# A change to a kernel

A Trainium2 kernel in raw Bass. Each change is traced through the code before it is run; then its result is given, and at the end why.

## The inputs

From the reference program:

~~~python
D_MODEL = 1024
BATCH = 1
SEQ = 128
DEPTH = 2
DEC_BATCH = 1
DEC_SEQ = 512
PAST_LEN = 128
GRID_W = 64
HEAD_DIM = 64
NA_HEADS = 4
NA_WIN_ROWS = 8
NA_WIN_COLS = 16
NA_QCOLS = 16
NA_KCOLS = 32
POOL_GROUPS = 4
POOL_GW = 64
POOL_WINDOWS = (2, 4, 8, 16)
MLA_HEADS = 4
MLA_Q_RANK = 256
MLA_KV_RANK = 128
MLA_NOPE = 64
MLA_ROPE = 32
MLA_V = 64
SWA_HEADS = 4
SWA_KV_HEADS = 2
SWA_WINDOW = 128
SWA_BLOCK = 128
D_FF = 4 * D_MODEL
Q_BLOCK = 128
ROPE_THETA = 10000.0
EPS = 1e-6
NEG = -1e30
IN_SIZES = (NA_HEADS * HEAD_DIM, NA_HEADS * HEAD_DIM, NA_HEADS * HEAD_DIM,
            POOL_GROUPS * POOL_GW,
            MLA_Q_RANK, MLA_KV_RANK, MLA_ROPE,
            SWA_HEADS * HEAD_DIM, SWA_KV_HEADS * HEAD_DIM, SWA_KV_HEADS * HEAD_DIM)
IN_COLS = sum(IN_SIZES)
MIX_WIDTH = NA_HEADS * HEAD_DIM + POOL_GROUPS * POOL_GW + MLA_HEADS * MLA_V + SWA_HEADS * HEAD_DIM
kernel_name = 'hybrid_dit_parallel_heads_step'
~~~

The reference program's inputs, by name, type and shape:

~~~text
x_prompt: float32 [1, 128, 1024]
x_sample: float32 [1, 512, 1024]
cache_na_k: float32 [1, 2, 128, 4, 64]
cache_na_v: float32 [1, 2, 128, 4, 64]
cache_mla_ckv: float32 [1, 2, 128, 128]
cache_mla_kpe: float32 [1, 2, 128, 32]
cache_swa_k: float32 [1, 2, 128, 2, 64]
cache_swa_v: float32 [1, 2, 128, 2, 64]
c: float32 [1, 1024]
c_ctx: float32 [1024]
norm1: float32 [2, 1024]
norm2: float32 [2, 1024]
w_ada: float32 [2, 1024, 6144]
b_ada: float32 [2, 6144]
w_in: float32 [2, 1024, 1952]
w_out: float32 [2, 1024, 1024]
na_q_norm: float32 [2, 64]
na_k_norm: float32 [2, 64]
na_rpb: float32 [2, 4, 15, 31]
pool_w: float32 [2, 4, 64, 64]
pool_scale: float32 [2, 256]
mla_q_a_norm: float32 [2, 256]
mla_w_uq: float32 [2, 256, 384]
mla_kv_norm: float32 [2, 128]
mla_w_ukv: float32 [2, 128, 512]
mla_q_norm: float32 [2, 96]
mla_k_norm: float32 [2, 96]
swa_q_norm: float32 [2, 64]
swa_k_norm: float32 [2, 64]
swa_sink: float32 [2, 4]
mlp_w1: float32 [2, 1024, 4096]
mlp_w2: float32 [2, 4096, 1024]
~~~

## The kernel

This version passes the check below. Parts that the changes do not touch are left out, as marked.

~~~python
from contextlib import ExitStack
import numpy as np
import concourse.bass as bass
from concourse import mybir
ALU = mybir.AluOpType
ACT = mybir.ActivationFunctionType
AX_X = mybir.AxisListType.X
F32 = mybir.dt.float32
F32R = mybir.dt.float32r
P = 128
D = 1024
KC = D // P
DEPTH = 2
# ... lines 14 to 16 left out
HALF = NTOK // 2
# ... lines 18 to 20 left out
D_FF = 4 * D
# ... lines 22 to 27 left out
KV_RANK, Q_RANK, NOPE, ROPE, DV = 128, 256, 64, 32, 64
QK = NOPE + ROPE
SCALE = HD ** -0.5
SCALE_C = QK ** -0.5
COLS = {"naq": 0, "nak": 256, "nav": 512, "pool": 768, "cq": 1024, "ckv": 1280, "swq": 1440, "swkv": 1696}
KPE = 1408
UW = 256
# ... lines 35 to 41 stand in the diff
SHIFT1, SCALE1, GATE1, SHIFT2, SCALE2, GATE2 = (8 * i for i in range(6))
ADA_GROUPS = 12
EARLY = 4
GAINS = {"na_q_norm": 64, "na_k_norm": 64, "swa_q_norm": 64, "swa_k_norm": 64, "mla_q_a_norm": 256,
         "mla_q_norm": 96, "mla_k_norm": 96, "mla_kv_norm": 128, "swa_sink": 4}
GAIN_AT = dict(zip(GAINS, np.cumsum([0, *GAINS.values()])[:-1].tolist()))
NGAIN = sum(GAINS.values())
def weight_units():
    out = []
    for l in range(DEPTH):
        out += [(l, n) for n in ("cq", "ckv", "up", "naq", "nak", "nav", "swq", "swkv", "pool")]
        out += [(l, "wo", j) for j in range(D // UW)]
# ... lines 54 to 59 left out
def psum_steps():
    proj, trans, acc = [], [], []
    trans += [("x", c, "act") for c in range(KC)] + [("vec", l, "act") for l in range(DEPTH)]
    for l in range(DEPTH):
# ... lines 64 to 70 left out
        acc += [(l, "wo", d, "dve") for d in range(KC)] + [(l, "sum2", "dve")]
# ... lines 72 to 76 left out
def keys_of(kind, block):
    if block is None:
        return 1
    return {"C": 5, "A": 3, "D": 3 if block in (0, 3) else 4}[kind]
# ... lines 81 to 83 left out
        self.at = {s[:-1]: i for i, s in enumerate(steps)}
# ... lines 85 to 87 left out
class Linked:
    def __init__(self, eng, own):
        self.eng, self.own, self.count = eng, own, {}
    def __call__(self, ins, sem=None):
        sem = self.own if sem is None else sem
# ... lines 93 to 95 left out
        self.eng.wait_ge(sem, self.count[key])
def hybrid_kernel(nc, a, o):
# ... lines 98 to 101 left out
    trans_ix, acc_ix = Index(trans), Index(acc)
    pairs = [(l, *p) for l in range(DEPTH) for kind in "CAD" for p in attention_pairs(kind)]
    pair_at = {p: i for i, p in enumerate(pairs)}
    def signals(i, h=1):
        before = sum(2 if p[1] == "C" else 1 for p in pairs[:i])
        return before + (h + 1 if pairs[i][1] == "C" else 1)
    xupd = []
    for l in range(DEPTH):
        xupd += [(l, "wo", d) for d in range(KC)] + [(l, "y", g, d) for g in range(GROUPS) for d in range(KC)]
# ... lines 111 to 113 left out
    def at(name, off, shape, dt=F32):
        size = int(np.prod(shape[1:]))
        assert off + size <= room, (name, off + size, room)
        return nc.alloc_sbuf_tensor_at(name, shape, dt, offset=base + 4 * off)
    top = [0]
    def sb(name, shape, dt=F32):
        size = (int(np.prod(shape[1:])) + 7) // 8 * 8
        top[0] += size
        return at(name, top[0] - size, shape, dt)
    xT = sb("xT", [P, KC, NTOK])
    h_hi = sb("h_hi", [P, KC, NTOK], F32R)
    h_lo = sb("h_lo", [P, KC, NTOK], F32R)
# ... lines 126 to 132 stand in the diff
    ones = sb("ones", [P, P])
    gains = sb("gains", [P, NGAIN])
    rope_d = sb("rope_d", [P, 2, 4, HD])
    rope_c = sb("rope_c", [P, 2, 4, ROPE])
    band = sb("band", [P, 2, P])
    col_mask = sb("col_mask", [P, 3, KCOLS])
    mod = sb("mod", [P, 2, 48, 2])
    vcol = sb("vcol", [P, DEPTH, NVEC])
    cond = sb("cond", [P, KC, 32])
    pool_w = sb("pool_w", [P, 2, P])
    cache_in = sb("cache_in", [P, 128 + 32 + 256 + 128])
    acol = sb("acol", [P, KC, 2])
    cexp = sb("cexp", [P, 16])
    hstat = sb("hstat", [P, 24])
    mx = sb("mx", [P, 2, 2])
    nb = sb("nb", [P, 2, 2])
    lsum = sb("lsum", [P, 2, 2])
    rinv = sb("rinv", [P, 2, 2])
    sink_e = sb("sink_e", [P, 2, 2])
    A0 = top[0]
# ... lines 153 to 159 stand in the diff
    z_sq = at("z_sq", A0 + 11520, [P, 2, NTOK])
    sq = at("sq", A0 + 12800, [P, 2, NTOK])
    xr = at("xr", A0 + 14080, [P, 2, NTOK])
    hf = at("hf", A0 + 15360, [P, 2, NTOK])
    rstd = at("rstd", A0 + 12160, [P, NTOK])
    c_q = at("c_q", A0, [P, 4, NTOK])
    c_k = at("c_k", A0 + 2560, [P, 4, NTOK + PAST])
    c_v = at("c_v", A0 + 5632, [P, NT + 1, 256])
    T0 = A0 + 7168
# ... lines 169 to 181 left out
    a_q = at("a_q", A0, [P, 4, NTOK])
    a_k = at("a_k", A0 + 2560, [P, 2, NTOK + PAST])
    a_v = at("a_v", A0 + 4096, [P, NCB, 2, 256])
    a_vx = at("a_vx", A0 + 6144, [P, 2, 256])
    a_bias = at("a_bias", A0 + 6656, [P, 8, 4, 48])
    d_q = at("d_q", A0 + 8192, [P, 4, NTOK])
    d_k = at("d_k", A0 + 10752, [P, NTOK + PAST])
    d_v = at("d_v", A0 + 11520, [P, NT + 1, P])
    T1 = A0 + 12288
# ... lines 191 to 202 left out
    ada_row = at("ada_row", A0 + 16704, [P, 512])
    y_out = at("y_out", A0, [P, 2, D])
    ctx = ExitStack()
    with ctx:
        ps = ctx.enter_context(nc.psum_tensor("ps", [P, 4096], F32))
        rpb_pad = nc.dram_tensor("rpb_pad", (DEPTH, 60, 64), F32).ap()
        nav_rows = nc.dram_tensor("nav_rows", (DEPTH, LAT, 256), F32).ap()
        def sem(name):
            return ctx.enter_context(nc.semaphore(name))
# ... lines 212 to 219 stand in the diff
        pool_ready = [sem("pool_ready0"), sem("pool_ready1")]
        rinv_ready = sem("rinv_ready")
        out_st0, out_st1, out_ckv = sem("out_st0"), sem("out_st1"), sem("out_ckv")
        out_y = [sem("out_y0"), sem("out_y1")]
        consts_set, pads_set = sem("consts_set"), sem("pads_set")
        pool_chain = sem("pool_chain")
        xr_ready, dv_ready = sem("xr_ready"), sem("dv_ready")
        t_done, p_done, m_done, y_done = sem("t_done"), sem("p_done"), sem("m_done"), sem("y_done")
        ada_used, ada_turned = sem("ada_used"), sem("ada_turned")
        scored, turned, pv_done = sem("scored"), sem("turned"), sem("pv_done")
# ... lines 230 to 236 left out
        w_lo_ready, t_dve, m_dve, y_read = sem("w_lo_ready"), sem("t_dve"), sem("m_dve"), sem("y_read")
# ... lines 238 to 244 left out
        def bank(b, n=512):
            return ps[:, 512 * b:512 * b + n]
        def trans_view(i, width):
            b = 2 if i % 2 == 0 else 6
            return ps[:, 512 * b:512 * b + width]
# ... lines 250 to 256 left out
        def acc_view(i):
            b = acc_banks(i)
            return ps[:, 512 * b:512 * b + 1024].rearrange("p (a n) -> p a n", a=2)[:, :, 0:HALF]
# ... lines 260 to 266 left out
        def wait_unit_done(eng, n):
            u = units[n]
            l, kind = u[0], u[1]
            if kind in ("w1", "w2"):
                g, j = u[2], u[3]
                if kind == "w1":
                    eng.wait_ge(m_done, acc_ix.at[(l, "z", g, 2 * j + 1)] + 1)
                else:
                    eng.wait_ge(y_done, (l * GROUPS + g) * KC + 4 * j + 4)
            elif kind == "wo":
                eng.wait_ge(m_done, acc_ix.at[(l, "wo", 2 * u[2] + 1)] + 1)
            elif kind == "pool":
                eng.wait_ge(m_done, acc_ix.at[(l, "pool", 1)] + 1)
            elif kind == "up":
                eng.wait_ge(p_done, proj_at[(l, "ukv", NT)] + 1)
            else:
                eng.wait_ge(p_done, proj_at[(l, kind, NT - 1)] + 1)
# ... lines 284 to 315 left out
        def mixed_at(l, pair):
            kind, b, hp = pair
            chunk = {"C": 4, "A": 0, "D": 6}[kind] + hp
# ... lines 319 to 325 left out
        def scores(i, pair):
            kind, b, _ = pair
            n = keys_of(kind, b) * P
            if kind == "C":
                return ps[:, 0:2048].rearrange("p (h n) -> p h n", h=2)[:, :, 0:n]
            off = 1024 * (i % 2)
            return ps[:, off:off + 1024].rearrange("p (h n) -> p h n", h=2)[:, :, 0:n]
        def probs(i, pair):
            kind, b, _ = pair
            return (pr_c if kind == "C" else pr_a)[:, i % 2, :, 0:keys_of(kind, b) * P]
# ... lines 336 to 348 stand in the diff
        def ada_banks(first):
            return (6, 6) if first % 48 == 32 else (4, 5)
        def ada_ticks_of(first):
            return ONE_BANK if first % 48 == 32 else TWO_BANKS
        def ada_unit_place(u):
            return u // 48, u % 48
        def window_sums(do, eng, l, c, s0, s1, rc):
            x = pool_in[:, c, :]
            do(eng.tensor_tensor(s0[:, 1:SEG], x[:, 0:SEG - 1], x[:, 1:SEG], ALU.add))
            do(eng.tensor_tensor(s1[:, 2:SEG - 1], s0[:, 1:SEG - 2], s0[:, 3:SEG], ALU.add))
            if c:
                do(eng.tensor_tensor(s0[:, 4:SEG - 3], s1[:, 2:SEG - 5], s1[:, 6:SEG - 1], ALU.add))
                do(eng.tensor_tensor(s1[:, 8:SEG - 7], s0[:, 4:SEG - 11], s0[:, 12:SEG - 3], ALU.add))
            eng.wait_ge(rc_dma[c], 16 * (l + 1))
            e = slice(PAD, SEG - PAD)
            do(eng.tensor_tensor(s0[0:64, e], s0[0:64, e], rc[0:64, e], ALU.mult))
            do(eng.tensor_tensor(s0[64:128, e], s1[64:128, e], rc[64:128, e], ALU.mult))
            do(eng.tensor_tensor(x[:, e], s0[:, e], x[:, e], ALU.subtract), pool_ready[c])
        block = ctx.enter_context(nc.Block())
        @block.sync
        def _(sp):
            def row(ap, n):
                return ap.rearrange("(r c) -> r c", r=n)
            def load_weights(n):
                if n >= len(units):
                    return
                if n >= 2:
                    sp.wait_ge(w_lo_ready, n - 1)
# ... lines 377 to 379 left out
                if kind == "up":
                    sp.dma_start(dst[:, 0:768].rearrange("p (k c) -> p k c", k=2),
                                 a["mla_w_uq"][l].rearrange("(k p) c -> p k c", p=P)).then_inc(w_dma[n % 2], 16)
                    sp.dma_start(dst[:, 768:1280], a["mla_w_ukv"][l]).then_inc(w_dma[n % 2], 16)
                    return
                if kind == "w2":
                    g, j = u[2], u[3]
                    src = a["mlp_w2"][l, 512 * g:512 * g + 512, 512 * j:512 * j + 512]
                    sp.dma_start(dst.rearrange("p (k c) -> p k c", k=GC),
                                 src.rearrange("(k p) c -> p k c", p=P)).then_inc(w_dma[n % 2], 16)
                    return
                if kind == "wo":
                    src = a["w_out"][l, :, UW * u[2]:UW * u[2] + UW]
                elif kind == "w1":
                    c = 512 * u[2] + UW * u[3]
                    src = a["mlp_w1"][l, :, c:c + UW]
                else:
                    src = a["w_in"][l, :, COLS[kind]:COLS[kind] + UW]
# ... lines 398 to 429 stand in the diff
                    sp.wait_ge(st_normed, norm_at(l - 1, "swkv") + 1)
                    sp.wait_ge(t_done, trans_ix.at[(l - 1, "swk", 0)] + 1)
                    sp.wait_ge(p_normed, pair_at[(l - 1, "D", 3, 1)] + 1)
                    sp.wait_ge(m_done, acc_ix.at[(l - 1, "mix", 1)] + 1)
                for name, w in GAINS.items():
                    sp.dma_start(gains[:, GAIN_AT[name]:GAIN_AT[name] + w],
                                 a[name][l].unsqueeze(0).broadcast_to([P, w])).then_inc(gain_dma, 16)
                sp.dma_start(cache_in[:, 0:128], a["cache_mla_ckv"][0, l]).then_inc(cache_dma, 16)
                sp.dma_start(cache_in[:, 128:160], a["cache_mla_kpe"][0, l]).then_inc(cache_dma, 16)
                sp.dma_start(cache_in[:, 160:416], a["cache_na_k"][0, l].rearrange("t h d -> t (h d)")).then_inc(cache_dma, 16)
                sp.dma_start(cache_in[:, 416:544], a["cache_swa_k"][0, l].rearrange("t h d -> t (h d)")).then_inc(cache_dma, 16)
                sp.wait_ge(consts_set, 1)
                for g in range(4):
# ... lines 443 to 451 stand in the diff
                sp.dma_start(a_vx[:, 1, :], a["cache_na_v"][0, l].rearrange("t h d -> t (h d)")).then_inc(ad_cache_dma, 16)
                sp.dma_start(d_v[:, NT, :], a["cache_swa_v"][0, l].rearrange("t h d -> t (h d)")).then_inc(ad_cache_dma, 16)
                sp.wait_ge(rpb_dma, 32 * DEPTH)
                for r in range(ROWS):
                    src = bass.AP(rpb_pad.tensor, offset=(60 * l + 4 * r) * 64, ap=[[1, QC], [64, 32], [1, 48]])
                    sp.dma_start(a_bias[QC * r:QC * r + QC, :, :, :].rearrange("p r h c -> p (r h) c"), src)\
# ... lines 458 to 468 stand in the diff
                sp.wait_ge(t_act, trans_ix.last_reader(trans_ix.at[("out", t)])[1])
                dst = o["y_prompt"][0] if t == 0 else o["y_sample"][0, P * (t - 1):P * t]
                sp.dma_start(dst, y_out[:, t % 2, :]).then_inc(out_y[t % 2], 16)
            sp.wait_ge(out_y[0], 16 * 3)
            sp.wait_ge(out_y[1], 16 * 2)
            sp.wait_ge(out_ckv, 32 * DEPTH)
            sp.wait_ge(out_st0, 48 * DEPTH)
            sp.wait_ge(out_st1, 16 * DEPTH)
        @block.gpsimd
        def _(pool):
# ... lines 479 to 481 left out
            do(pool.memset(cond[:, :, :], 0.0))
# ... lines 483 to 486 left out
            for l in range(DEPTH):
                pool.dma_start(rpb_in[:, l, 16:47], a["na_rpb"][l].rearrange("r h c -> (r h) c")).then_inc(rpb_dma, 16)
            pool.wait_ge(rpb_dma, 16 * DEPTH)
            for l in range(DEPTH):
                pool.dma_start(rpb_pad[l], rpb_in[:, l, :]).then_inc(rpb_dma, 16)
            pool.wait_ge(rpb_dma, 32 * DEPTH)
            def scale_x(nrm):
                pool.wait_ge(rstd_ready, nrm + 1)
                for c in range(KC):
                    if c >= 2:
                        pool.wait_ge(hf_ready, KC * nrm + c - 1)
                    do(pool.tensor_tensor(xr[:, c % 2, :], xT[:, c, :], rstd[:, :], ALU.mult), xr_ready)
            def normalise(l, kinds):
                for pair in [p for kind in kinds for p in attention_pairs(kind)]:
                    i = pair_at[(l, *pair)]
# ... lines 502 to 505 left out
            for l in range(DEPTH):
                scale_x(2 * l)
                normalise(l, "C")
                pool.wait_ge(pv_done, pair_at[(l, "C", 3, 1)] + 1)
# ... lines 510 to 520 left out
                pool.wait_ge(m_act, acc_ix.last_reader(acc_ix.at[(l, "pool", 0)])[1])
                pool.wait_ge(m_done, acc_ix.at[(l, "pool", 1)] + 1)
# ... lines 523 to 526 left out
        def _(act):
# ... lines 528 to 541 left out
            def ada_tick(first, k):
                unit = ada_ticks_of(first)[k][1]
                if unit and unit[1] % 4 == 3:
                    u = first + unit[1]
                    act.wait_ge(ada_used, u + 1)
                    if u >= 4:
                        act.wait_ge(ada_turned, u // 4)
                    copy(ada_row[:, :], bank(ada_banks(first)[0]), ada_rows)
            def ada_ticks(first, ks):
                for k in ks:
                    ada_tick(first, k)
            def squares(nrm, x_ready):
                for c in range(KC):
                    x_ready(c)
                    if c >= 2:
                        act.wait_ge(sum_used, (KC - 1) * nrm + c - 1)
                    do(nc.scalar.activation(sq[:, c % 2, :], xT[:, c, :], ACT.Square), sq_ready)
                l, name = nrm // 2, ("sum1", "sum2")[nrm % 2]
                act.wait_ge(m_dve, acc_ix.last_reader(acc_ix.at[(l, name)])[1])
                do(nc.scalar.activation(rstd[:, :], rstd[:, :], ACT.Sqrt), sqrt_ready)
            def h_halves(nrm, chunks=range(KC)):
                for c in chunks:
                    act.wait_ge(hf_ready, KC * nrm + c + 1)
# ... lines 565 to 610 left out
            def attention(l, kind_list):
                todo = [(pair_at[(l, *p)], p) for kind in kind_list for p in attention_pairs(kind)]
                def exps(i, pair):
# ... lines 614 to 618 left out
                    if kind == "D":
# ... lines 620 to 626 left out
                def take_turned(i, pair):
                    act.wait_ge(turned, i + 1)
                    if i >= 2:
                        act.wait_ge(pv_done, i - 1)
                    dst, n = probs_t(i, pair), keys_of(pair[0], pair[1])
                    w = min(n, 4) * P
                    src = ps[:, 2048:3072].rearrange("p (h n) -> p h n", h=2)[:, :, 0:w]
                    if n == 5:
                        copy(dst[:, :, 0:w], src)
                        copy(dst[:, :, w:w + P], ps[:, 3072:3072 + 2 * P].rearrange("p (h n) -> p h n", h=2), pt_ready)
                    else:
                        copy(dst[:, :, 0:w], src, pt_ready)
                def take_out(i, pair):
                    act.wait_ge(pv_done, i + 1)
# ... lines 641 to 654 left out
            for l in range(DEPTH):
                act.wait_ge(t_done, KC + l + 1)
                copy(vcol[:, l, :], trans_view(KC + l, NVEC), t_act)
            do(nc.scalar.activation(cexp[:, :], vcol[:, 0, R_C:NVEC], ACT.Exp, scale=-1.0), cond_exp)
            squares(0, lambda c: None)
            split_hi(0)
            ada_ticks(0, range(18))
            for l in range(DEPTH):
                U = 45 * l
# ... lines 664 to 670 stand in the diff
                        split_hi(U + n + 1)
                    for t in range(tiles):
                        evacuate(l, name, t, dst(t), cols)
                        if t == 1 and root_of:
                            root(l, root_of)
                unit(0, "cq", lambda t: cq_st[:, t, :], 256)
                square(l, "cq")
                unit(1, "ckv", lambda t: ckv_st[:, t, :], 160, "cq")
                square(l, "ckv")
# ... lines 680 to 686 stand in the diff
                act.wait_ge(out_ckv, 32 * (l + 1))
                act.wait_ge(kpe_copied, l + 1)
                unit(2, "uq", lambda t: q_st[:, t, :], 4 * QK)
# ... lines 690 to 700 stand in the diff
                unit(3, "naq", lambda t: st[:, 0, t, :], 256)
                square(l, "naq")
                unit(4, "nak", lambda t: st[:, 1, t, :], 256, "naq")
                square(l, "nak")
                turn(l, "naq", 0)
                turn(l, "naq", 1)
                unit(5, "nav", lambda t: st[:, 0, t, :], 256, "nak")
# ... lines 708 to 732 left out
                act.wait_ge(m_done, acc_ix.at[(l, "pool", 1)] + 1)
# ... lines 734 to 736 left out
                for c in range(2):
                    i = acc_ix.at[(l, "pool", c)]
                    act.wait_ge(m_done, i + 1)
# ... lines 740 to 744 left out
                ada_ticks(48 * l + 32, range(5))
                for c in range(2):
                    i = acc_ix.at[(l, "mix", c)]
                    act.wait_ge(m_done, i + 1)
                    copy(h_hi[:, 2 + c, :].rearrange("p (a n) -> p a n", a=2), acc_view(i), mixp_hi,
                         scale=vcol[:, l, R_PS + c:R_PS + c + 1])
                attention(l, "AD")
# ... lines 752 to 765 stand in the diff
                    if u[1] == "w1":
                        g = u[2]
                        gg = l * GROUPS + g
                        for c in (2 * u[3], 2 * u[3] + 1):
                            zi = gg * GC + c
                            i = acc_ix.at[(l, "z", g, c)]
                            act.wait_ge(m_done, i + 1)
# ... lines 773 to 780 left out
            for t in range(NT):
# ... lines 782 to 785 left out
                copy(y_out[:, t % 2, :], trans_view(i, D), t_act)
        @block.vector
        def _(dve):
# ... lines 789 to 799 left out
            def ada_tick(first, k):
                turned = ada_ticks_of(first)[k][0]
                if turned:
                    u = first + 4 * turned[1]
                    l, c = ada_unit_place(u)
                    dve.wait_ge(ada_turned, u // 4 + 1)
                    m = mod[:, l % 2, c:c + 4, :]
                    do(V.tensor_reduce(m, bank(ada_banks(first)[1]).rearrange("p (c j m) -> p c m j", c=4, j=4)[:, :, 0:2, :],
# ... lines 808 to 810 left out
            def ada_ticks(first, ks):
                for k in ks:
                    ada_tick(first, k)
            def mean(nrm):
                l, which = nrm // 2, nrm % 2
                i = acc_ix.at[(l, ("sum1", "sum2")[which])]
                dve.wait_ge(m_done, i + 1)
                do(V.tensor_scalar(rstd[:, :].rearrange("p (a n) -> p a n", a=2), acc_view(i), 1.0 / D, EPS,
# ... lines 819 to 825 stand in the diff
                gain = vcol[:, l, (R_N1, R_N2)[which]:(R_N1, R_N2)[which] + KC].unsqueeze(2).broadcast_to([P, KC, 2])
                do(V.scalar_tensor_tensor(acol[:, :, :], mod[:, l % 2, sc:sc + KC, :], 1.0, gain, ALU.add, ALU.mult))
                def lo(c):
# ... lines 829 to 834 stand in the diff
                                           mod[:, l % 2, sh + c, m:m + 1], ALU.mult, ALU.add), hf_ready if m else None)
                    if c:
                        lo(c - 1)
                lo(KC - 1)
            def rope(x, tab, tmp):
                do(V.tensor_tensor(tmp[:, 0], x, tab[:, 0], ALU.mult))
                def quarters(v, s):
# ... lines 842 to 845 left out
            def norm(l, n):
# ... lines 847 to 864 left out
                last = n in ("cq", "ckv", "naq", "nak")
                do(V.tensor_tensor(x, x, row.broadcast_to(shape), ALU.mult), st_normed if last else None)
                if last:
# ... lines 868 to 893 left out
            def attention(l, kind_list):
                todo = [(pair_at[(l, *p)], p) for kind in kind_list for p in attention_pairs(kind)]
                def maxima(i, pair):
# ... lines 897 to 916 left out
                    if kind == "D" and b is not None:
# ... lines 918 to 930 left out
                def reciprocals(i, pair):
                    dve.wait_ge(exp_done, signals(i))
                    if pair[0] == "D":
# ... lines 934 to 948 left out
            def add_gated(d, gate, v, sem):
                x = xT[:, d, :]
                for m, dst, src in ((0, x[:, 0:CTX], v[:, 0, 0:CTX]), (1, x[:, CTX:HALF], v[:, 0, CTX:HALF]),
                                    (1, x[:, HALF:NTOK], v[:, 1, :])):
                    last = dst.shape[1] == HALF
                    do(V.scalar_tensor_tensor(dst, src, gate[:, m:m + 1], dst, ALU.mult, ALU.add),
                       sem if last else None)
# ... lines 956 to 959 left out
            do(V.tensor_tensor(cond[:, :, 0:2].rearrange("p k m -> p m k"),
                               vcol[:, 0, R_C:NVEC].rearrange("p (m k) -> p m k", m=2),
                               cexp[:, :].rearrange("p (m k) -> p m k", m=2), ALU.mult), cond_ready)
            do(V.memset(hstat[:, :], 1.0))
            mean(0)
            split_lo(0)
            ada_ticks(0, range(18))
            dve.wait_ge(const_dma, 64)
            for l in range(DEPTH):
                U = 45 * l
# ... lines 970 to 976 stand in the diff
                split_lo(U + 1)
                split_lo(U + 2)
                norm(l, "cq")
# ... lines 980 to 986 stand in the diff
                do(V.tensor_copy(k_st[:, NT, :, NOPE:QK],
# ... lines 988 to 996 stand in the diff
                norm(l, "naq")
                split_lo(U + 6)
                norm(l, "nak")
                split_lo(U + 7)
                split_lo(U + 8)
                norm(l, "swq")
                norm(l, "swkv")
                split_lo(U + 9)
                dve.wait_ge(m_act, acc_ix.last_reader(acc_ix.at[(l, "pool", 1)])[1])
                window_sums(do, dve, l, 1, pool_s[:, 0, :], pool_s[:, 1, :], pool_rc)
                ada_ticks(48 * l + 32, range(5))
                for c in range(2):
                    i = acc_ix.at[(l, "mix", c)]
# ... lines 1010 to 1013 left out
                                              ALU.mult, ALU.subtract), m_dve)
                dve.wait_ge(bias_dma, 16 * ROWS * (l + 1))
                attention(l, "AD")
                for j in range(4):
                    split_lo(U + 9 + j + 1)
                    for d in (2 * j, 2 * j + 1):
                        i = acc_ix.at[(l, "wo", d)]
# ... lines 1021 to 1029 stand in the diff
                    g = u[2]
                    gg = l * GROUPS + g
                    if u[1] == "w1":
                        for c in (2 * u[3], 2 * u[3] + 1):
                            dve.wait_ge(m_act, acc_ix.last_reader(acc_ix.at[(l, "z", g, c)])[1])
                            do(V.tensor_tensor(z_sq[:, c % 2, :], z_relu[:, c % 2, :], z_relu[:, c % 2, :],
                                               ALU.mult), z_sq_ready)
                            dve.wait_ge(z_hi_ready, gg * GC + c + 1)
# ... lines 1038 to 1040 left out
                    else:
                        for d in range(4 * u[3], 4 * u[3] + 4):
                            dve.wait_ge(y_done, gg * KC + d + 1)
                            b = 4 + 2 * (d % 2)
                            v = ps[:, 512 * b:512 * b + 1024].rearrange("p (a n) -> p a n", a=2)[:, :, 0:HALF]
                            add_gated(d, mod[:, l % 2, GATE2 + d, :], v, y_read)
        @block.tensor
        def _(pe):
            M = nc.tensor
            did = {"p": 0, "t": 0, "m": 0, "y": 0, "ada": 0, "pair": 0}
            def quiet():
                if did["p"]:
                    pe.wait_ge(p_read, did["p"])
                for n, ix, by_act, by_dve in (("t", trans_ix, t_act, t_dve), ("m", acc_ix, m_act, m_dve)):
# ... lines 1055 to 1068 left out
            def transpose_step(key, pieces):
# ... lines 1070 to 1074 left out
                for src, c in pieces:
                    last = M.transpose(v[0:src.shape[1], c:c + src.shape[0]], src,
                                       ident[0:src.shape[0], 0:src.shape[0]])
                last.then_inc(t_done, 1)
                did["t"] += 1
            def begin_acc(key):
                i = acc_ix.at[key]
                assert i == did["m"], (key, i, did)
                before = [j for j in range(i) if acc_banks(j) == acc_banks(i)]
                if before:
                    wait_read(acc_ix, before[-1], m_act, m_dve)
                did["m"] += 1
                return acc_view(i)
            def three(out, w_pair, x_pair, first, last):
                w, wl = w_pair
                x, xl = x_pair
                for n, (lhs, rhs) in enumerate(((w, x), (w, xl), (wl, x))):
                    for a_ in range(2):
                        ins = M.matmul(out[:, a_, :], lhs, rhs[:, HALF * a_:HALF * a_ + HALF],
                                       start=first and n == 0, stop=last and n == 2)
                return ins
            def ada_tick(first, k):
                turned, unit = ada_ticks_of(first)[k]
                b_acc, b_turn = ada_banks(first)
                if turned:
                    q = first // 4 + turned[1]
# ... lines 1101 to 1103 left out
                    for j in range(4):
                        last = M.transpose(bank(b_turn)[:, P * j:P * j + P], ada_row[:, P * j:P * j + P], ident[:, :])
                    last.then_inc(ada_turned, 1)
                if unit:
                    u = first + unit[1]
                    wait_ada(pe, u)
                    if u % 4 == 0 and u:
# ... lines 1111 to 1121 stand in the diff
                for k in ks:
                    ada_tick(first, k)
            def sums(l, which):
                nrm = 2 * l + (which == "sum2")
                out = begin_acc((l, which))
                for c in range(KC):
                    pe.wait_ge(sq_ready, KC * nrm + c + 1)
                    for a_ in range(2):
                        last = M.matmul(out[:, a_, :], ones[:, :], sq[:, c % 2, HALF * a_:HALF * a_ + HALF],
                                        start=c == 0, stop=c == KC - 1)
                    last.then_inc(sum_used if c < KC - 1 else m_done, 1)
            def project(l, n, name, tiles=NT, wait_h=None):
                s = n % 2
                pe.wait_ge(w_lo_ready, n + 1)
                for t in range(tiles):
# ... lines 1137 to 1151 left out
                    for k in range(kk):
                        if wait_h is not None and t == 0:
                            pe.wait_ge(h_lo_ready, wait_h + k + 1)
                        for q, (p, r) in enumerate(((0, 0), (1, 0), (0, 1))):
                            last = M.matmul(bank(i % 2)[:, 0:cols], x[p][:, k, :], w[r][:, k, :],
                                            start=k == 0 and q == 0, stop=k == kk - 1 and q == 2)
                    last.then_inc(p_done, 1)
                    did["p"] += 1
            def attention(l, kind_list):
                todo = [(pair_at[(l, *p)], p) for kind in kind_list for p in attention_pairs(kind)]
                def score(i, pair):
# ... lines 1163 to 1166 left out
                    for h in range(2):
# ... lines 1168 to 1188 left out
                        for n, (c, rhs) in enumerate(keys):
# ... lines 1190 to 1193 left out
                            last = M.matmul(dst, lhs, rhs, start=True, stop=True, skip_group_check=True)
                        if h or kind == "C":
                            last.then_inc(scored, 1)
                def turn(i, pair):
# ... lines 1198 to 1200 left out
                    for h in range(2):
                        for j in range(keys_of(pair[0], pair[1])):
                            c = 2048 + 512 * h + P * j if j < 4 else 3072 + P * h
                            last = M.transpose(ps[:, c:c + P], probs(i, pair)[:, h, P * j:P * j + P], ident[:, :])
                    last.then_inc(turned, 1)
                def values(i, pair):
# ... lines 1207 to 1211 left out
                    for j in range(n):
                        for h in range(2):
# ... lines 1214 to 1223 left out
                            last = M.matmul(ps[64 * h:64 * h + 64, 3584:3584 + P], v,
                                            probs_t(i, pair)[:, h, P * j:P * j + P], start=j == 0, stop=j == n - 1)
                    last.then_inc(pv_done, 1)
# ... lines 1227 to 1240 left out
            pe.wait_ge(vec_dma, 16 * 6 * DEPTH)
            for l in range(DEPTH):
                transpose_step(("vec", l), [(vec_in[0:NVEC, l, :], 0)])
            sums(0, "sum1")
            pe.wait_ge(cond_ready, 1)
            ada_ticks(0, range(18))
            for l in range(DEPTH):
                U = 45 * l
                quiet()
                if l:
# ... lines 1251 to 1263 stand in the diff
                               + [(cache_in[:, 0:P], NTOK)])
                pe.wait_ge(t_dve, 3 * l + 2)
# ... lines 1266 to 1276 stand in the diff
                quiet()
                attention(l, "C")
                quiet()
                project(l, U + 3, "naq")
                project(l, U + 4, "nak")
                pe.wait_ge(st_normed, norm_at(l, "naq") + 1)
                for hp in range(2):
# ... lines 1284 to 1296 left out
                for c in range(2):
                    out = begin_acc((l, "pool", c))
                    w = [x[:, (U + 8) % 2, :].rearrange("p (k c) -> p k c", k=KC)[:, :, P * c:P * c + P] for x in (w_hi, w_lo)]
                    for k in range(KC):
                        last = three(out, (w[0][:, k, :], w[1][:, k, :]), (h_hi[:, k, :], h_lo[:, k, :]), k == 0, k == KC - 1)
                    last.then_inc(m_done, 1)
# ... lines 1303 to 1307 left out
                ada_ticks(48 * l + 32, range(5))
                for c in range(2):
# ... lines 1310 to 1313 left out
                    M.matmul(out[:, 0, 0:CTX], pool_w[:, c, :], pool_in[:, c, PAD:PAD + CTX], start=True, stop=True)
                    M.matmul(out[:, 0, CTX:HALF], pool_w[:, c, :], pool_in[:, c, lat:cut], start=True, stop=True)
                    M.matmul(out[:, 1, :], pool_w[:, c, :], pool_in[:, c, cut:lat + LAT], start=True, stop=True)\
                        .then_inc(m_done, 1)
# ... lines 1318 to 1324 left out
                for j in range(4):
# ... lines 1326 to 1328 left out
                    for d in (2 * j, 2 * j + 1):
                        out = begin_acc((l, "wo", d))
                        c = P * (d % 2)
                        order = (4, 5, 0, 1, 2, 3, 6, 7)
                        for k in order:
                            last = three(out, (w[0][:, k, c:c + P], w[1][:, k, c:c + P]), (mixed(k, 0), mixed(k, 1)),
                                         k == order[0], k == order[-1])
                        last.then_inc(m_done, 1)
                quiet()
                sums(l, "sum2")
                if l + 1 < DEPTH:
                    ada_ticks(48 * (l + 1), range(18))
                for n in range(13, 45):
# ... lines 1342 to 1346 left out
                    if u[1] == "w1":
                        w = [x[:, s, :].rearrange("p (k c) -> p k c", k=KC) for x in (w_hi, w_lo)]
                        for cc in range(2):
                            out = begin_acc((l, "z", g, 2 * j + cc))
                            c = P * cc
                            for k in range(KC):
                                if (g, j, cc) == (0, 0, 0):
                                    pe.wait_ge(h_lo_ready, (2 * l + 1) * KC + k + 1)
                                last = three(out, (w[0][:, k, c:c + P], w[1][:, k, c:c + P]),
                                             (h_hi[:, k, :], h_lo[:, k, :]), k == 0, k == KC - 1)
                            last.then_inc(m_done, 1)
                    else:
                        w = [x[:, s, :].rearrange("p (k c) -> p k c", k=GC) for x in (w_hi, w_lo)]
                        pe.wait_ge(z_lo_ready, (gg + 1) * GC)
                        for dd in range(4):
# ... lines 1362 to 1367 left out
                            out = ps[:, 512 * b:512 * b + 1024].rearrange("p (a n) -> p a n", a=2)[:, :, 0:HALF]
                            c = P * dd
                            for k in range(GC):
                                slot = GC * (g % 2) + k
                                last = three(out, (w[0][:, k, c:c + P], w[1][:, k, c:c + P]),
                                             (z_hi[:, slot, :], z_lo[:, slot, :]), k == 0, k == GC - 1)
                            last.then_inc(y_done, 1)
# ... lines 1375 to 1403 left out
        for n, at in ((CTX, PAD), (LAT, PAD + CTX + 2 * PAD)):
# ... lines 1405 to 1409 left out
_INS = ["x_prompt", "x_sample", "cache_na_k", "cache_na_v", "cache_mla_ckv", "cache_mla_kpe", "cache_swa_k",
        "cache_swa_v", "c", "c_ctx", "norm1", "norm2", "w_ada", "b_ada", "w_in", "w_out", "na_q_norm", "na_k_norm",
        "na_rpb", "pool_w", "pool_scale", "mla_q_a_norm", "mla_w_uq", "mla_kv_norm", "mla_w_ukv", "mla_q_norm",
        "mla_k_norm", "swa_q_norm", "swa_k_norm", "swa_sink", "mlp_w1", "mlp_w2"]
_OUTS = {"y_prompt": (1, CTX, D), "y_sample": (1, LAT, D), "na_k_new": (1, DEPTH, CTX, 4, HD),
         "na_v_new": (1, DEPTH, CTX, 4, HD), "mla_ckv_new": (1, DEPTH, CTX, KV_RANK),
         "mla_kpe_new": (1, DEPTH, CTX, ROPE), "swa_k_new": (1, DEPTH, CTX, 2, HD), "swa_v_new": (1, DEPTH, CTX, 2, HD)}
# ... lines 1417 to 1428 left out
~~~

## The check

Each version is built for the chip and then run in the instruction-level simulator with its race detector on. The run must end, and the outputs must be finite and agree with the reference within bounds. A version can fail by a data race, a semaphore race, a deadlock, NaN or inf, wrong values, a read of memory that it has not written, or a refusal by the build. The simulator fills memory that was never written with NaN and refuses most reads of bytes that still belong to an earlier tile.

## Change 1, to the kernel above

~~~diff
--- before.py
+++ after.py
@@ -35,7 +35,18 @@
 WU = KC * UW
 GROUPS = 8
 GC = D_FF // P // GROUPS
-N_FIRST = 6
+AR, AC = 4, 256
+N_UNITS = 48 * DEPTH
+OWN, OVER_MIX, FIRST, ROOM = 2, 2, 6, 12
+def ada_place(u):
+    seq, k = u // 16 % 3, u % 16
+    if u < FIRST:
+        return OWN + OVER_MIX + u
+    if seq == 0 and u >= 48 and k < ROOM:
+        return OWN + OVER_MIX + FIRST + k
+    return u % OWN if seq == 2 or (seq == 0 and u >= 48) else u % (OWN + OVER_MIX)
+def ada_before(u):
+    return [v for v in range(u) if ada_place(v) == ada_place(u)]
 NCB, QC, KCOLS = 4, 16, 32
 KEY_START = [min(max(min(max(QC * b - 8, 0), GRID_W - 16), 0), GRID_W - KCOLS) for b in range(NCB)]
 R_ADA, R_N1, R_N2, R_PS, R_C, NVEC = 0, 48, 56, 64, 66, 82
@@ -126,7 +137,8 @@
     w_raw = sb("w_raw", [P, 2, WU])
     w_hi = sb("w_hi", [P, 2, WU], F32R)
     w_lo = sb("w_lo", [P, 2, WU], F32R)
-    ada_w = sb("ada_w", [P, 2, KC, P])
+    ada_own = sb("ada_own", [P, OWN, AR, AC])
+    ada_mix = at("ada_mix", top[0], [P, OVER_MIX, AR, AC])
     mixc_hi = sb("mixc_hi", [P, 2, NTOK], F32R)
     mixc_lo = sb("mixc_lo", [P, 2, NTOK], F32R)
     ident = sb("ident", [P, P])
@@ -153,7 +165,8 @@
     x_in = at("x_in", A0, [P, NT, D])
     vec_in = at("vec_in", A0 + NT * D, [P, DEPTH, P])
     rpb_in = at("rpb_in", A0 + 5376, [60, DEPTH, 64])
-    ada_first = at("ada_first", A0 + 5504, [P, N_FIRST, KC, P])
+    ada_first = at("ada_first", A0 + 5504, [P, FIRST, AR, AC])
+    ada_room = at("ada_room", A0, [P, ROOM, AR, AC])
     z_hi = at("z_hi", A0, [P, 2 * GC, NTOK], F32R)
     z_lo = at("z_lo", A0 + 5120, [P, 2 * GC, NTOK], F32R)
     z_relu = at("z_relu", A0 + 10240, [P, 2, NTOK])
@@ -212,8 +225,7 @@
         x_in_dma, vec_dma, const_dma, gain_dma = sem("x_in_dma"), sem("vec_dma"), sem("const_dma"), sem("gain_dma")
         cache_dma, pool_w_dma = sem("cache_dma"), sem("pool_w_dma")
         w_dma = [sem("w_dma0"), sem("w_dma1")]
-        ada_dma = [sem("ada_dma0"), sem("ada_dma1")]
-        ada_first_dma = [sem(f"ada_first_dma{i}") for i in range(N_FIRST)]
+        ada_dma = [sem(f"ada_dma{i}") for i in range(OWN + OVER_MIX + FIRST + ROOM)]
         av_dma, nav_dma, ad_cache_dma, rpb_dma, bias_dma = (
             sem("av_dma"), sem("nav_dma"), sem("ad_cache_dma"), sem("rpb_dma"), sem("bias_dma"))
         rc_dma = [sem("rc_dma0"), sem("rc_dma1")]
@@ -336,13 +348,13 @@
         def probs_t(i, pair):
             kind, b, _ = pair
             return (pt_c if kind == "C" else pt_a)[:, i % 2, :, 0:keys_of(kind, b) * P]
-        def ada_slot(u):
-            return ada_first[:, u] if u < N_FIRST else ada_w[:, u % 2]
+        ada_slots = [x[:, i] for x, n in ((ada_own, OWN), (ada_mix, OVER_MIX), (ada_first, FIRST), (ada_room, ROOM))
+                     for i in range(n)]
         def wait_ada(eng, u):
-            if u < N_FIRST:
-                eng.wait_ge(ada_first_dma[u], 16)
-            else:
-                eng.wait_ge(ada_dma[u % 2], 16 * ((u - N_FIRST) // 2 + 1))
+            eng.wait_ge(ada_dma[ada_place(u)], 16 * (len(ada_before(u)) + 1))
+        def late_ticks(l, stage):
+            cuts = ((0, 0, 9, 14, 18), (0, 9, 13, 16, 18))[min(l, 1)]
+            return range(cuts[stage], cuts[stage + 1])
         TWO_BANKS = [(("turn", (k - 5) // 4) if k >= 5 and k % 4 == 1 else None, ("unit", k) if k < 16 else None)
                      for k in range(18)]
         ONE_BANK = [(("turn", k // 5), None) if k % 5 == 4 else (None, ("unit", k - k // 5)) for k in range(20)]
@@ -398,32 +410,29 @@
                 sp.dma_start(dst.rearrange("p (k c) -> p k c", k=KC),
                              src.rearrange("(k p) c -> p k c", p=P)).then_inc(w_dma[n % 2], 16)
             def load_ada(u):
-                if u >= 48 * DEPTH:
-                    return
-                if u >= N_FIRST + 2:
-                    sp.wait_ge(ada_used, u - 1)
-                l, c = ada_unit_place(u)
-                sp.dma_start(ada_slot(u), a["w_ada"][l, :, P * c:P * c + P].rearrange("(k p) c -> p k c", p=P))\
-                  .then_inc(ada_dma[u % 2] if u >= N_FIRST else ada_first_dma[u], 16)
-            def ada_ticks(first, ks=range(16)):
+                before, place = ada_before(u), ada_place(u)
+                if before:
+                    sp.wait_ge(ada_used, before[-1] + 1)
+                k, c = 512 * (u % 2), AC * (u % 48 // 2)
+                sp.dma_start(ada_slots[place], a["w_ada"][u // 48, k:k + 512, c:c + AC].rearrange("(k p) c -> p k c", p=P))\
+                  .then_inc(ada_dma[place], 16)
+            def load_adas(first, ks):
                 for k in ks:
-                    load_ada(first + k + 2)
+                    load_ada(first + k)
             sp.dma_start(x_in[:, 0, :], a["x_prompt"][0]).then_inc(x_in_dma, 16)
             sp.dma_start(x_in[:, 1:NT, :], a["x_sample"][0].rearrange("(t p) d -> p t d", p=P)).then_inc(x_in_dma, 16)
             for l in range(DEPTH):
                 for r, src, n in ((R_ADA, a["b_ada"][l], 48), (R_N1, a["norm1"][l], 8), (R_N2, a["norm2"][l], 8),
                                   (R_PS, a["pool_scale"][l], 2), (R_C, a["c_ctx"], 8), (R_C + 8, a["c"][0], 8)):
                     sp.dma_start(vec_in[r:r + n, l, :], row(src, n)).then_inc(vec_dma, 16)
-            for u in range(N_FIRST + 2):
-                load_ada(u)
+            load_adas(0, range(FIRST + OWN + OVER_MIX))
             sp.dma_start(rope_d[:, :, :, :], a["rope_d"]).then_inc(const_dma, 16)
             sp.dma_start(rope_c[:, :, :, :], a["rope_c"]).then_inc(const_dma, 16)
             sp.dma_start(band[:, :, :], a["band"]).then_inc(const_dma, 16)
             sp.dma_start(col_mask[:, :, :], a["col_mask"]).then_inc(const_dma, 16)
             load_weights(0)
             load_weights(1)
-            for u in range(N_FIRST + 2, 18):
-                load_ada(u)
+            load_adas(0, range(FIRST + OWN + OVER_MIX, 16))
             for l in range(DEPTH):
                 U = 45 * l
                 if l:
@@ -443,9 +452,11 @@
                     q = 64 * (g % 2)
                     sp.dma_start(pool_w[q:q + 64, g // 2, q:q + 64], a["pool_w"][l, g]).then_inc(pool_w_dma, 16)
                 load_weights(U + 2)
-                ada_ticks(48 * l + 16, range(4))
+                if l:
+                    sp.wait_ge(m_done, acc_ix.at[(l - 1, "wo", KC - 1)] + 1)
+                load_adas(48 * l + 16, range(8))
                 load_weights(U + 3)
-                ada_ticks(48 * l + 16, range(4, 16))
+                load_adas(48 * l + 16, range(8, 16))
                 for n in (4, 5, 6):
                     load_weights(U + n)
                 sp.wait_ge(pv_done, pair_at[(l, "C", 3, 1)] + 1)
@@ -458,11 +469,17 @@
                       .then_inc(bias_dma, 16)
                 for n in (7, 8, 9, 10):
                     load_weights(U + n)
-                ada_ticks(48 * l + 32)
+                load_adas(48 * l + 32, range(16))
                 for n in (11, 12, 13, 14):
                     load_weights(U + n)
+                    if l + 1 < DEPTH:
+                        if n == 12:
+                            sp.wait_ge(pv_done, pair_at[(l, "D", 3, 1)] + 1)
+                            load_adas(48 * (l + 1), range(6))
+                        if n == 13:
+                            load_adas(48 * (l + 1), range(6, ROOM))
                 if l + 1 < DEPTH:
-                    ada_ticks(48 * (l + 1))
+                    load_adas(48 * (l + 1), range(ROOM, 16))
                 for n in range(15, 47):
                     load_weights(U + n)
             for t in range(NT):
@@ -664,7 +681,7 @@
                 if l:
                     squares(2 * l, lambda c: act.wait_ge(y_read, (l * GROUPS - 1) * KC + c + 1))
                 late = 48 * l + 16
-                ada_ticks(late, range(4))
+                ada_ticks(late, late_ticks(l, 0))
                 h_halves(2 * l)
                 def unit(n, name, dst, cols, root_of=None, tiles=NT, split=True):
                     if split:
@@ -680,7 +697,7 @@
                 turn(l, "cq", 0)
                 turn(l, "cq", 1)
                 root(l, "ckv")
-                ada_ticks(late, range(4, 9))
+                ada_ticks(late, late_ticks(l, 1))
                 turn(l, "ckv", 0)
                 act.dma_start(o["mla_ckv_new"][0, l], ckv_st[:, 0, 0:KV_RANK]).then_inc(out_ckv, 16)
                 act.dma_start(o["mla_kpe_new"][0, l], ckv_st[:, 0, KV_RANK:KV_RANK + ROPE]).then_inc(out_ckv, 16)
@@ -690,11 +707,11 @@
                 square(l, "q")
                 unit(2, "ukv", lambda t: None, 0, "q", NT + 1, split=False)
                 square(l, "k")
-                ada_ticks(late, range(9, 14))
+                ada_ticks(late, late_ticks(l, 2))
                 for h in range(4):
                     turn(l, "q", h)
                 root(l, "k")
-                ada_ticks(late, range(14, 18))
+                ada_ticks(late, late_ticks(l, 3))
                 for h in range(4):
                     turn(l, "k", h)
                 attention(l, "C")
@@ -752,14 +769,12 @@
                 for j in range(4):
                     split_hi(U + 9 + j + 1)
                 squares(2 * l + 1, lambda c: act.wait_ge(m_dve, acc_ix.last_reader(acc_ix.at[(l, "wo", c)])[1]))
-                if l + 1 < DEPTH:
-                    ada_ticks(48 * (l + 1), range(4))
+                more = l + 1 < DEPTH
+                ada_ticks(48 * (l + 1), range(8 * more))
                 h_halves(2 * l + 1, range(4))
-                if l + 1 < DEPTH:
-                    ada_ticks(48 * (l + 1), range(4, 8))
+                ada_ticks(48 * (l + 1), range(8 * more, 12 * more))
                 h_halves(2 * l + 1, range(4, KC))
-                if l + 1 < DEPTH:
-                    ada_ticks(48 * (l + 1), range(8, 18))
+                ada_ticks(48 * (l + 1), range(12 * more, 18 * more))
                 for n in range(13, 45):
                     split_hi(U + n + 1)
                     u = units[U + n]
@@ -819,7 +834,7 @@
                                    ALU.mult, ALU.add), m_dve)
                 dve.wait_ge(sqrt_ready, nrm + 1)
                 do(V.reciprocal(rstd[:, :], rstd[:, :]), rstd_ready)
-            def h_of(nrm):
+            def h_of(nrm, between={}):
                 l, which = nrm // 2, nrm % 2
                 sc = (SCALE1, SCALE2)[which]
                 sh = (SHIFT1, SHIFT2)[which]
@@ -829,6 +844,8 @@
                     dve.wait_ge(h_hi_ready, KC * nrm + c + 1)
                     do(V.tensor_tensor(h_lo[:, c, :], hf[:, c % 2, :], f32(h_hi[:, c, :]), ALU.subtract), h_lo_ready)
                 for c in range(KC):
+                    if c in between:
+                        between[c]()
                     dve.wait_ge(xr_ready, KC * nrm + c + 1)
                     for m, (s, e) in enumerate(((0, CTX), (CTX, NTOK))):
                         do(V.tensor_scalar(hf[:, c % 2, s:e], xr[:, c % 2, s:e], acol[:, c, m:m + 1],
@@ -970,7 +987,7 @@
                 if l:
                     mean(2 * l)
                 late = 48 * l + 16
-                ada_ticks(late, range(4))
+                ada_ticks(late, late_ticks(l, 0))
                 h_of(2 * l)
                 dve.wait_ge(gain_dma, 16 * len(GAINS) * (l + 1))
                 dve.wait_ge(cache_dma, 64 * (l + 1))
@@ -980,7 +997,7 @@
                 turn(l, "cq", 0)
                 turn(l, "cq", 1)
                 norm(l, "ckv")
-                ada_ticks(late, range(4, 9))
+                ada_ticks(late, late_ticks(l, 1))
                 turn(l, "ckv", 0)
                 do(V.tensor_copy(k_st[:, 0:NT, :, NOPE:QK],
                                  ckv_st[:, :, KV_RANK:KV_RANK + ROPE].unsqueeze(2).broadcast_to([P, NT, 4, ROPE])))
@@ -988,9 +1005,9 @@
                                  cache_in[:, 128:160].unsqueeze(1).broadcast_to([P, 4, ROPE])), kpe_copied)
                 split_lo(U + 3)
                 norm(l, "q")
-                ada_ticks(late, range(9, 14))
+                ada_ticks(late, late_ticks(l, 2))
                 norm(l, "k")
-                ada_ticks(late, range(14, 18))
+                ada_ticks(late, late_ticks(l, 3))
                 attention(l, "C")
                 split_lo(U + 4)
                 split_lo(U + 5)
@@ -1021,9 +1038,10 @@
                         dve.wait_ge(m_done, i + 1)
                         add_gated(d, mod[:, l % 2, GATE1 + d, :], acc_view(i), m_dve)
                 mean(2 * l + 1)
-                h_of(2 * l + 1)
-                if l + 1 < DEPTH:
-                    ada_ticks(48 * (l + 1), range(18))
+                more = l + 1 < DEPTH
+                h_of(2 * l + 1, {0: lambda: ada_ticks(48 * (l + 1), range(6 * more)),
+                                 4: lambda: ada_ticks(48 * (l + 1), range(6 * more, 14 * more))})
+                ada_ticks(48 * (l + 1), range(14 * more, 18 * more))
                 for n in range(13, 45):
                     split_lo(U + n + 1)
                     u = units[U + n]
@@ -1111,11 +1129,11 @@
                         pe.wait_ge(ada_rows, u // 4)
                         if b_acc == b_turn and unit[1]:
                             pe.wait_ge(ada_reduced, u // 4)
-                    c = 512 * b_acc + P * (u % 4)
-                    for kc in range(KC):
-                        j = kc % 4
-                        last = M.matmul(ps[32 * j:32 * j + 32, c:c + P], cond[:, kc, :], ada_slot(u)[:, kc, :],
-                                        start=kc < 4, stop=kc >= 4, skip_group_check=True)
+                    c = 512 * b_acc + AC * (u % 4 // 2)
+                    for j in range(AR):
+                        last = M.matmul(ps[32 * j:32 * j + 32, c:c + AC], cond[:, AR * (u % 2) + j, :],
+                                        ada_slots[ada_place(u)][:, j, :], start=u % 2 == 0, stop=u % 2 == 1,
+                                        skip_group_check=True)
                     last.then_inc(ada_used, 1)
                     did["ada"] += 1
             def ada_ticks(first, ks):
@@ -1251,13 +1269,13 @@
                     sums(l, "sum1")
                     quiet()
                 late = 48 * l + 16
-                ada_ticks(late, range(4))
+                ada_ticks(late, late_ticks(l, 0))
                 project(l, U, "cq", wait_h=2 * l * KC)
                 project(l, U + 1, "ckv")
                 pe.wait_ge(st_normed, norm_at(l, "cq") + 1)
                 for c in range(2):
                     transpose_step((l, "cq", c), [(cq_st[:, t, P * c:P * c + P], P * t) for t in range(NT)])
-                ada_ticks(late, range(4, 9))
+                ada_ticks(late, late_ticks(l, 1))
                 pe.wait_ge(st_normed, norm_at(l, "ckv") + 1)
                 pe.wait_ge(cache_dma, 64 * (l + 1))
                 transpose_step((l, "ckv", 0), [(ckv_st[:, t, 0:P], P * t) for t in range(NT)]
@@ -1266,11 +1284,11 @@
                 project(l, U + 2, "uq")
                 pe.wait_ge(t_dve, 3 * l + 3)
                 project(l, U + 2, "ukv", NT + 1)
-                ada_ticks(late, range(9, 14))
+                ada_ticks(late, late_ticks(l, 2))
                 pe.wait_ge(st_normed, norm_at(l, "q") + 1)
                 for h in range(4):
                     transpose_step((l, "q", h), [(q_st[:, t, QK * h:QK * h + QK], P * t) for t in range(NT)])
-                ada_ticks(late, range(14, 18))
+                ada_ticks(late, late_ticks(l, 3))
                 pe.wait_ge(st_normed, norm_at(l, "k") + 1)
                 for h in range(4):
                     transpose_step((l, "k", h), [(k_st[:, t, h, :], P * t) for t in range(NT + 1)])
~~~

### Trace

**Step 1. The hunks.**
- Constants: units become 4 k-rows by 256 columns, placed in 22 places (OWN 0-1, OVER_MIX 2-3, FIRST 4-9, ROOM 10-21).
- SBUF: `ada_w` becomes `ada_own`; `ada_mix` is laid at `top[0]`, over `mixc_hi`/`mixc_lo`; `ada_first` is reshaped; `ada_room` is added at `A0`.
- Semaphores: one `ada_dma` per place; `wait_ada` counts earlier users.
- `late_ticks` gives per-layer cuts.
- Sync queue: `load_ada` and `load_adas`, with new waits on `m_done` and `pv_done`.
- ACT and DVE: ticks moved; `h_of` gets `between`.
- PE: N=256 matmuls, four per unit, starting on even units.

**Step 2. Do the units still cover the matrix?** u=0 loads rows 0-511 of columns 0-255 and u=1 loads rows 512-1023 of the same columns. Each layer has 24 column groups times 2, so 48 units. Four units make 512 columns, which matches `c:c+4` in the reduction. `cond[:, AR * (u % 2) + j, :]` selects the matching k chunk. Sizes agree.

**Step 3. Does a start flag harm a neighbouring group in the bank?** u%4=0,1 fill columns 0-255 and u%4=2,3 fill 256-511 of the same bank. The start at u%4=2 clears written-bits over the bank and quadrant, but not data, as the Trainium skill's PSUM page states. The first pair has already finished accumulating, so nothing is lost. The layer-1 cut at 9 leaves unit 8 open until unit 9. The printed steps between are projections into banks 0/1 and transposes in banks 2-3 and 6-7, not bank 4.

**Step 4. Places and reuse.** Units 0-5 take 4-9; 6,7,8,9 take 2,3,0,1; 10 takes 2 with before [6], so the sync queue waits `ada_used` >= 7, which unit 6's matmul gives. Unit 16 takes 0 with before [8, 12] and waits for 13. Unit 34 takes 0 with before ending at 32 and waits for 33. Units 48-59 take 10-21, each used once. Unit 60 takes 0 after 46 and waits for 47. A place's next load waits for its last reader, so no two increments of one `ada_dma` are in flight together.

**Step 5. `ada_mix` against `mixc`.** It holds 2048 floats, lying over `mixc_hi` (1280) and part of `mixc_lo`. All units 16-31 are consumed by the PE before `attention(l, "C")`, and the mixed outputs come after `pv_done`. In layer 1 the sync queue executes `sp.wait_ge(m_done, acc_ix.at[(l - 1, "wo", KC - 1)] + 1)` before loading 64 and up, after the last `wo` matmuls have read `mixc`. Sequence 2 uses only places 0-1. That overlap is ordered.

**Step 6. Can the layer-1 cut block?** `late_ticks(1, 0)` is 0..8, so the PE needs unit 72 first. The queue issues 64-71, then `load_weights(U + 3)`, which is unit 48 and waits `w_lo_ready` >= 47, hence `split_lo(46)`. DVE reaches it after ticks 0-8 (only the turn at k=5) and `h_of`; ACT tick 8 copies nothing, and `split_hi(46)` opens `unit(0, ...)`. None needs unit 72, so the queue moves on and loads it. No cycle.

**Step 7. Can the moved DVE ticks block?** Between chunks 3 and 4, DVE runs ticks 6..13, with turns at 9 and 13. The turn at 13 needs ACT's copy at tick 11. ACT reaches it after `h_halves(2l+1, range(4))`, which needs `hf_ready` through chunk 3, already emitted. The turn at 17 comes after all chunks. No cycle in the printed lines.

**Step 8. What else lies under `ada_room`?** Its size is 12·4·256 = 12288 floats, so A0 to A0+12288. `z_sq` at A0+11520 with 2·NTOK floats meets `sq` at A0+12800, and `z_hi` of 8·NTOK meets `z_lo` at +5120, so NTOK is 640. `d_v` ends at 11520+768 = 12288, so the room matches the A/D operands, and `pv_done` of pair ("D", 3, 1) guards those. But `rstd = at("rstd", A0 + 12160, [P, NTOK])` spans 12160 to 12800. Slot 11 of the room spans 11264 to 12288. The overlap is 12160-12288: 128 floats, namely row j=3, columns 128-255 of unit 59.

**Step 9. Is `rstd` live while unit 59 is?** In layer 0 the queue issues unit 59 after `load_weights(13)`, during `wo`. Its only reader is PE tick 11 of `ada_ticks(48 * (l + 1), range(18))`, after `sums(l, "sum2")`. DVE meanwhile runs `mean(1)`, which waits only `m_done` of sum2 and writes all 640 columns of `rstd`; ACT then takes the square root and DVE the reciprocal in place.

Does anything order the load and that write? DVE never waits `ada_dma[21]`; in the printed code only the PE does, at unit 59, after sum2 has been signalled. DVE did pass `split_lo(U + 13)`, but that weight DMA was issued before unit 59's, and the skill's DMA page says issue on a queue does not order completion. So the DMA write and the DVE write to the same bytes are unordered.

**Step 10. Could the PE finish with unit 59 before `rstd` is written?** At u=56 the PE waits `ada_rows` >= 14, which ACT gives at tick 7. That tick follows `squares(2l+1)`, whose last act is the Sqrt on `rstd`, after `mean`. So unit 59 is always read after `rstd` was written. Either 128 weights are variances, or the late DMA overwrites `rstd` under its users. No schedule keeps both right.

**Step 11. The other users of the room.** `z_hi`, `z_lo` and `z_relu` are written after z matmuls that the PE issues behind all 18 ticks. `sq` starts at 12800 and `xr` and `hf` lie higher. Only `rstd` collides.

**Step 12. Weighing.** Places, accumulation and waits hold in the printed lines. The certain fault is slot 11 of `ada_room` over `rstd` in layer 0: an unordered DMA write against a DVE write, which the race detector should meet before the comparison. On a chip the values would be wrong. The forecast is a data race.

Verdict before the run: it fails with a data race (chance of passing: 4 in 100).

### Result

The version failed with a data race.

~~~text
RaceCondition: Single-core race (core 0)
WRITE(rstd_91) without proper synchronization with prior op WRITE(ada_room_83) that updates ada_dma21 to 16, but this WRITE only waited on ada_dma21 >= 0. The prior op is SDMA packets on HWDGE queue of SP (qSPDynamicHW) engines 0,1,2,3,4,5,6,7,8,9,10,11,12,13,14,15 (#119 on engine 0).
Prior Instruction I-305 :  SP DMACopy out=[dt.float32@ada_room_83_set+11264:[[12288, 128], [256, 4], [1, 256]]] in=[dt.float32@in_w_ada_set+9438464:[[6144, 128], [786432, 4], [1, 256]]] queue=qSPDynamicHW mode=Copy oob_is_err=True cce_op=AluOpType.bypass single_packet=False ant_dge_precooked=True  update:S[ada_dma21]+=16
Current Instruction I-4705 : DVE TensorScalarPtr wait:S[m_done]>=14 out=[dt.float32@rstd_91_set:[[640, 128], [1, 640]]] in=[dt.float32@ps_set:[[4096, 128], [512, 2], [1, 320]], 0.0009765625, 0.000001] op0=AluOpType.mult reverse0=False op1=AluOpType.add reverse1=False apply_transpose=False is_tensor_scalar_addr=False is_scalar_tensor_tensor=False is_tensor_tensor_scan=False negate_second_output=False  update:S[m_dve]++1
~~~

## Trying a fix

Steps 8 and 9 found this fault. The DVE write at I-4705 to `rstd_91` waits `m_done` >= 14 and nothing on `ada_dma21`; the prior op, I-305, is unit 59's DMA at `ada_room` offset 11264, slot 11. The repair tried here keeps the room below `A0 + 12160`; eleven slots end at 11264.

~~~diff
--- before.py
+++ after.py
@@ -38,5 +38,5 @@
 AR, AC = 4, 256
 N_UNITS = 48 * DEPTH
-OWN, OVER_MIX, FIRST, ROOM = 2, 2, 6, 12
+OWN, OVER_MIX, FIRST, ROOM = 2, 2, 6, 11
 def ada_place(u):
     seq, k = u // 16 % 3, u % 16
~~~

With `ROOM` at 11 no slot of the room meets `rstd`. Unit 59 moves to place 1, behind unit 47, and `load_adas` issues it after `load_weights(14)`. Unit 61 then follows it and waits `ada_used` >= 60, which the PE gives without needing later weights, so no cycle appears. The waits are recounted by `ada_before`. The remaining risk is a later fault in layer 1 that the early stop hid, or one resting on a left-out line. Chance of passing: 88 in 100.

The patched version passed the check.

The pass confirms that the overlap was the fault the check met and that none it hid shows there; the patched version was not run on a chip. The patch cures the fault, since room and `rstd` no longer share a byte. It gives up the twelfth early place: unit 59 now reuses place 1, is issued after `load_weights(14)`, and has units 61 and 63 queued behind it.

## Why change 1 failed

The deciding rule is that where tiles laid by offset share bytes, two accesses to those bytes need an order between them if at least one of the two is a write. The offsets come from the code. The Trainium skill's DMA page adds that a DMA's data has landed only once its full semaphore count has been awaited. Before the change the `ada_w` slots had bytes of their own and `ada_first` ended at A0+11648, short of `rstd`. A chip would be harmed too: weights or `rstd` would be wrong (not run).

The trace in hindsight. Steps 8 and 9 decided it. One detail is false: step 10 calls the spoilt weights variances, but ACT's Sqrt and DVE's reciprocal on `rstd` have both run before the PE reads unit 59, so they would be the reciprocals of the roots. Step 10's claim that no schedule keeps both right still holds: DVE's turn at tick 13 needs unit 59 before chunk 4, and Pool's chunks 6 and 7, which still read `rstd`, wait for `hf_ready` of chunks 4 and 5. The patched version's pass supports steps 4 to 7 for the check, since those lines stand there almost unchanged; only unit 59 and the later units of place 1 are queued differently from step 4. Steps 5, 6 and 9 leaned in part on bodies not printed, such as `split_lo`.

To carry over. When a buffer is laid at a fixed offset over scratch memory, compare its end, slot by slot, with every tile placed in that range, including small ones declared out of address order. For each overlap, look for waits, direct or through a chain of semaphores, that put the first write of one tile after the last use of the other. Where the earlier tile is loaded by a DMA, that means after the DMA's completion and after the last reader of what it loaded. Where both tiles must hold their data at once, no wait helps, and they must not share the bytes.
